# Reschedule of the hidden-row transposes among the first q/k projections on the tensor engine in `project`

A Trainium2 kernel in raw Bass, reviewed for correctness before it was run.

## The reference

~~~python
import jax
import jax.numpy as jnp
from jax import lax
import numpy as np
D_MODEL = 1024
BATCH = 1
SEQ = 128
DEPTH = 1
DEC_BATCH = 1
DEC_SEQ = 1024
PAST_LEN = 128
GRID_W = 64
MIX_W = D_MODEL
GLA_WIDTH = 512
GLA_HEADS = 4
GLA_DK = 64
GLA_DV = 128
GLA_LORA = 16
GLA_GATE_NORM = 16.0
GLA_CHUNK = 64
SWA_WIDTH = 512
SWA_HEAD_DIM = 64
SWA_HEADS = 8
SWA_KV_HEADS = 2
SWA_GROUP = 4
WINDOW = 128
ATTN_BLOCK = 128
ROPE_BASE = 10000.0
N_EXPERTS = 64
TOP_K = 8
N_EXPERT_GROUPS = 8
TOPK_GROUPS = 4
EXPERT_FF = 128
SHARED_FF = 256
ROUTED_SCALE = 2.5
EPS = 1e-6
IN_SIZES = (256, 256, 512, 512, 32, 512, 128, 128)
IN_COLS = 2336
kernel_name = "hybrid_gla_swa_moe_diffusion_step"
def rms_norm(x, g):
    xf = x.astype(jnp.float32)
    y = xf * lax.rsqrt(jnp.mean(xf * xf, axis=-1, keepdims=True) + EPS)
    return (y * g.astype(jnp.float32)).astype(x.dtype)
def adaln_params(cond, w_ada, b_ada):
    mod = jax.nn.silu(cond) @ w_ada + b_ada
    return [m[:, None, :] for m in jnp.split(mod, 6, axis=-1)]
def modulate(xn, shift, scale):
    return xn * (1 + scale) + shift
def split_cols(h):
    offs = np.cumsum(IN_SIZES)[:-1].tolist()
    return jnp.split(h, offs, axis=-1)
def axial_rope(x):
    t = x.shape[1]
    rows = t // GRID_W
    row = jnp.repeat(jnp.arange(rows), GRID_W)
    col = jnp.tile(jnp.arange(GRID_W), rows)
    half = SWA_HEAD_DIM // 2
    quarter = half // 2
    inv_freq = ROPE_BASE ** (-jnp.arange(quarter, dtype=jnp.float32) / quarter)
    def rot(xa, pos):
        ang = pos.astype(jnp.float32)[:, None] * inv_freq[None, :]
        cos = jnp.cos(ang)[None, :, None, :]
        sin = jnp.sin(ang)[None, :, None, :]
        x1, x2 = xa[..., :quarter], xa[..., quarter:]
        return jnp.concatenate([x1 * cos - x2 * sin, x1 * sin + x2 * cos], axis=-1)
    xf = x.astype(jnp.float32)
    out = jnp.concatenate([rot(xf[..., :half], row), rot(xf[..., half:], col)], axis=-1)
    return out.astype(x.dtype)
def sink_softmax(scores, sink, mask=None):
    if mask is not None:
        scores = jnp.where(mask, scores, -jnp.inf)
    m = jnp.maximum(jnp.max(scores, axis=-1, keepdims=True), sink)
    p = jnp.exp(scores - m)
    return p / (jnp.sum(p, axis=-1, keepdims=True) + jnp.exp(sink - m))
def gla_chunked(q, k, v, log_a, s0):
    b, t, h, dk = q.shape
    dv = v.shape[-1]
    n = t // GLA_CHUNK
    def to_chunks(z):
        return z.astype(jnp.float32).reshape(b, n, GLA_CHUNK, h, z.shape[-1]).transpose(1, 0, 3, 2, 4)
    causal = jnp.tril(jnp.ones((GLA_CHUNK, GLA_CHUNK), dtype=bool))
    def step(s, inp):
        qc, kc, vc, ac = inp
        cum = jnp.cumsum(ac, axis=2)
        o_inter = jnp.einsum('bhtk,bhkv->bhtv', qc * jnp.exp(cum), s)
        diff = cum[:, :, :, None, :] - cum[:, :, None, :, :]
        decay = jnp.exp(jnp.where(causal[None, None, :, :, None], diff, -jnp.inf))
        att = jnp.einsum('bhtk,bhsk,bhtsk->bhts', qc, kc, decay)
        o_intra = jnp.einsum('bhts,bhsv->bhtv', att, vc)
        last = cum[:, :, -1:, :]
        s_new = jnp.exp(last[:, :, 0, :, None]) * s + jnp.einsum(
            'bhsk,bhsv->bhkv', kc * jnp.exp(last - cum), vc)
        return s_new, o_inter + o_intra
    s_fin, o = lax.scan(step, s0.astype(jnp.float32),
                        (to_chunks(q), to_chunks(k), to_chunks(v), to_chunks(log_a)))
    o = o.transpose(1, 0, 3, 2, 4).reshape(b, t, h, dv)
    return o, s_fin
def gla_branch(q, k, v, g, lora, s0_f, s0_b, wa_f, ba_f, wa_b, ba_b, norm_g):
    b, t, _ = q.shape
    q = q.reshape(b, t, GLA_HEADS, GLA_DK) * (GLA_DK ** -0.5)
    k = k.reshape(b, t, GLA_HEADS, GLA_DK)
    v = v.reshape(b, t, GLA_HEADS, GLA_DV)
    lora_f, lora_b = jnp.split(lora, 2, axis=-1)
    def log_gate(z, wa, ba):
        pre = (z @ wa + ba).astype(jnp.float32)
        return (jax.nn.log_sigmoid(pre) / GLA_GATE_NORM).reshape(b, t, GLA_HEADS, GLA_DK)
    la_f = log_gate(lora_f, wa_f, ba_f)
    la_b = log_gate(lora_b, wa_b, ba_b)
    o_f, s_f = gla_chunked(q, k, v, la_f, s0_f)
    flip = lambda z: jnp.flip(z, axis=1)
    o_b, s_b = gla_chunked(flip(q), flip(k), flip(v), flip(la_b), s0_b)
    o = rms_norm(o_f + flip(o_b), norm_g)
    gate = jax.nn.silu(g.reshape(b, t, GLA_HEADS, GLA_DV).astype(jnp.float32))
    out = (o * gate).reshape(b, t, GLA_WIDTH).astype(g.dtype)
    return out, s_f.astype(v.dtype), s_b.astype(v.dtype)
def context_attention(q, k, v, sink):
    b, t = q.shape[:2]
    nb = t // ATTN_BLOCK
    qb = q.reshape(b, nb, ATTN_BLOCK, SWA_KV_HEADS, SWA_GROUP, SWA_HEAD_DIM).transpose(1, 0, 2, 3, 4, 5)
    sink_b = sink.astype(jnp.float32).reshape(SWA_KV_HEADS, SWA_GROUP)[None, :, :, None, None]
    scale = SWA_HEAD_DIM ** -0.5
    def one_block(qi):
        s = jnp.einsum('bqkgd,bskd->bkgqs', qi, k, preferred_element_type=jnp.float32) * scale
        p = sink_softmax(s, sink_b)
        return jnp.einsum('bkgqs,bskd->bqkgd', p.astype(v.dtype), v)
    o = lax.map(one_block, qb)
    return o.transpose(1, 0, 2, 3, 4, 5).reshape(b, t, SWA_WIDTH)
def latent_attention(q, k, v, k_ctx, v_ctx, sink):
    b, t = q.shape[:2]
    nb = t // ATTN_BLOCK
    lc = k_ctx.shape[1]
    qb = q.reshape(b, nb, ATTN_BLOCK, SWA_KV_HEADS, SWA_GROUP, SWA_HEAD_DIM)
    pad = ((0, 0), (ATTN_BLOCK, ATTN_BLOCK), (0, 0), (0, 0))
    kb = jnp.pad(k, pad).reshape(b, nb + 2, ATTN_BLOCK, SWA_KV_HEADS, SWA_HEAD_DIM)
    vb = jnp.pad(v, pad).reshape(b, nb + 2, ATTN_BLOCK, SWA_KV_HEADS, SWA_HEAD_DIM)
    kwin = jnp.concatenate([kb[:, :-2], kb[:, 1:-1], kb[:, 2:]], axis=2)
    vwin = jnp.concatenate([vb[:, :-2], vb[:, 1:-1], vb[:, 2:]], axis=2)
    blk = jnp.arange(nb)
    t_abs = blk[:, None] * ATTN_BLOCK + jnp.arange(ATTN_BLOCK)[None, :]
    s_abs = blk[:, None] * ATTN_BLOCK - ATTN_BLOCK + jnp.arange(3 * ATTN_BLOCK)[None, :]
    band = ((jnp.abs(t_abs[:, :, None] - s_abs[:, None, :]) <= WINDOW)
            & (s_abs[:, None, :] >= 0) & (s_abs[:, None, :] < t))
    mask = jnp.concatenate([jnp.ones((nb, ATTN_BLOCK, lc), dtype=bool), band], axis=-1)
    mask = mask[None, :, None, None, :, :]
    scale = SWA_HEAD_DIM ** -0.5
    s_ctx = jnp.einsum('bnqkgd,bskd->bnkgqs', qb, k_ctx, preferred_element_type=jnp.float32)
    s_band = jnp.einsum('bnqkgd,bnskd->bnkgqs', qb, kwin, preferred_element_type=jnp.float32)
    scores = jnp.concatenate([s_ctx, s_band], axis=-1) * scale
    sink_b = sink.astype(jnp.float32).reshape(SWA_KV_HEADS, SWA_GROUP)[None, None, :, :, None, None]
    p = sink_softmax(scores, sink_b, mask).astype(v.dtype)
    o = (jnp.einsum('bnkgqs,bskd->bnqkgd', p[..., :lc], v_ctx)
         + jnp.einsum('bnkgqs,bnskd->bnqkgd', p[..., lc:], vwin))
    return o.reshape(b, t, SWA_WIDTH)
def moe(x, router_w, router_bias, wg, wu, wd, swg, swu, swd):
    b, t, d = x.shape
    xt = x.reshape(b * t, d)
    scores = jax.nn.sigmoid((xt @ router_w).astype(jnp.float32))
    sel = scores + router_bias.astype(jnp.float32)
    grouped = sel.reshape(b * t, N_EXPERT_GROUPS, N_EXPERTS // N_EXPERT_GROUPS)
    group_score = jnp.sum(lax.top_k(grouped, 2)[0], axis=-1)
    _, top_groups = lax.top_k(group_score, TOPK_GROUPS)
    gmask = jnp.any(top_groups[..., None] == jnp.arange(N_EXPERT_GROUPS), axis=-2)
    emask = jnp.repeat(gmask, N_EXPERTS // N_EXPERT_GROUPS, axis=-1)
    _, idx = lax.top_k(jnp.where(emask, sel, -jnp.inf), TOP_K)
    w = jnp.take_along_axis(scores, idx, axis=-1)
    w = w / jnp.sum(w, axis=-1, keepdims=True) * ROUTED_SCALE
    gates = jnp.sum((idx[..., None] == jnp.arange(N_EXPERTS)).astype(jnp.float32) * w[..., None], axis=-2)
    h = jax.nn.silu(jnp.einsum('td,edf->tef', xt, wg)) * jnp.einsum('td,edf->tef', xt, wu)
    routed = jnp.einsum('tef,efd->td', h * gates[..., None].astype(h.dtype), wd)
    shared = (jax.nn.silu(xt @ swg) * (xt @ swu)) @ swd
    return (routed + shared).reshape(b, t, d)
def setup_inputs(seed: int = 0) -> dict:
    key = jax.random.key(seed)
    ks = jax.random.split(key, 32)
    L, D = DEPTH, D_MODEL
    def nrm(k, shape, scale):
        return jax.random.normal(k, shape, jnp.float32) * scale
    return {
        "x_prompt": nrm(ks[0], (BATCH, SEQ, D), 1.0),
        "x_sample": nrm(ks[1], (DEC_BATCH, DEC_SEQ, D), 1.0),
        "c": nrm(ks[2], (DEC_BATCH, D), 1.0),
        "cache_swa_k": nrm(ks[3], (DEC_BATCH, L, PAST_LEN, SWA_KV_HEADS, SWA_HEAD_DIM), 1.0),
        "cache_swa_v": nrm(ks[4], (DEC_BATCH, L, PAST_LEN, SWA_KV_HEADS, SWA_HEAD_DIM), 1.0),
        "state_gla_fwd": nrm(ks[5], (DEC_BATCH, L, GLA_HEADS, GLA_DK, GLA_DV), 0.5),
        "state_gla_bwd": nrm(ks[6], (DEC_BATCH, L, GLA_HEADS, GLA_DK, GLA_DV), 0.5),
        "c_ctx": nrm(ks[7], (D,), 1.0),
        "w_ada": nrm(ks[8], (L, D, 6 * D), 0.5 * D ** -0.5),
        "b_ada": nrm(ks[9], (L, 6 * D), 0.02),
        "norm_attn_g": 1.0 + nrm(ks[10], (L, D), 0.05),
        "norm_ffn_g": 1.0 + nrm(ks[11], (L, D), 0.05),
        "w_in": nrm(ks[12], (L, D, IN_COLS), D ** -0.5),
        "gla_wa_f": nrm(ks[13], (L, GLA_LORA, GLA_HEADS * GLA_DK), GLA_LORA ** -0.5),
        "gla_ba_f": nrm(ks[14], (L, GLA_HEADS * GLA_DK), 0.1),
        "gla_wa_b": nrm(ks[15], (L, GLA_LORA, GLA_HEADS * GLA_DK), GLA_LORA ** -0.5),
        "gla_ba_b": nrm(ks[16], (L, GLA_HEADS * GLA_DK), 0.1),
        "gla_norm_g": 1.0 + nrm(ks[17], (L, GLA_DV), 0.05),
        "swa_sink": nrm(ks[18], (L, SWA_HEADS), 0.5),
        "w_out": nrm(ks[19], (L, MIX_W, D), MIX_W ** -0.5),
        "router_w": nrm(ks[20], (L, D, N_EXPERTS), D ** -0.5),
        "router_bias": nrm(ks[21], (L, N_EXPERTS), 0.01),
        "exp_w_gate": nrm(ks[22], (L, N_EXPERTS, D, EXPERT_FF), D ** -0.5),
        "exp_w_up": nrm(ks[23], (L, N_EXPERTS, D, EXPERT_FF), D ** -0.5),
        "exp_w_down": nrm(ks[24], (L, N_EXPERTS, EXPERT_FF, D), EXPERT_FF ** -0.5),
        "sh_w_gate": nrm(ks[25], (L, D, SHARED_FF), D ** -0.5),
        "sh_w_up": nrm(ks[26], (L, D, SHARED_FF), D ** -0.5),
        "sh_w_down": nrm(ks[27], (L, SHARED_FF, D), SHARED_FF ** -0.5),
        "final_norm_g": 1.0 + nrm(ks[28], (D,), 0.05),
    }
def reference(x_prompt, x_sample, c, cache_swa_k, cache_swa_v, state_gla_fwd, state_gla_bwd,
              c_ctx, w_ada, b_ada, norm_attn_g, norm_ffn_g, w_in, gla_wa_f, gla_ba_f,
              gla_wa_b, gla_ba_b, gla_norm_g, swa_sink, w_out, router_w, router_bias,
              exp_w_gate, exp_w_up, exp_w_down, sh_w_gate, sh_w_up, sh_w_down, final_norm_g):
    xc = x_prompt
    xl = x_sample
    new_k, new_v, new_sf, new_sb = [], [], [], []
    for l in range(DEPTH):
        gla_p = (gla_wa_f[l], gla_ba_f[l], gla_wa_b[l], gla_ba_b[l], gla_norm_g[l])
        moe_p = (router_w[l], router_bias[l], exp_w_gate[l], exp_w_up[l], exp_w_down[l],
                 sh_w_gate[l], sh_w_up[l], sh_w_down[l])
        b, t, _ = xc.shape
        sh1, sc1, g1, sh2, sc2, g2 = adaln_params(c_ctx[None, :], w_ada[l], b_ada[l])
        h = modulate(rms_norm(xc, norm_attn_g[l]), sh1, sc1)
        q_g, k_g, v_g, g_g, lora, q_s, k_s, v_s = split_cols(h @ w_in[l])
        s_zero = jnp.zeros((b, GLA_HEADS, GLA_DK, GLA_DV), jnp.float32)
        gla_out, s_f, s_b = gla_branch(q_g, k_g, v_g, g_g, lora, s_zero, s_zero, *gla_p)
        kc = k_s.reshape(b, t, SWA_KV_HEADS, SWA_HEAD_DIM)
        vc = v_s.reshape(b, t, SWA_KV_HEADS, SWA_HEAD_DIM)
        attn_out = context_attention(q_s.reshape(b, t, SWA_HEADS, SWA_HEAD_DIM), kc, vc, swa_sink[l])
        xc = xc + g1 * (jnp.concatenate([gla_out, attn_out], axis=-1) @ w_out[l])
        xc = xc + g2 * moe(modulate(rms_norm(xc, norm_ffn_g[l]), sh2, sc2), *moe_p)
        new_k.append(kc)
        new_v.append(vc)
        new_sf.append(s_f)
        new_sb.append(s_b)
        b, t, _ = xl.shape
        sh1, sc1, g1, sh2, sc2, g2 = adaln_params(c, w_ada[l], b_ada[l])
        h = modulate(rms_norm(xl, norm_attn_g[l]), sh1, sc1)
        q_g, k_g, v_g, g_g, lora, q_s, k_s, v_s = split_cols(h @ w_in[l])
        gla_out, _, _ = gla_branch(q_g, k_g, v_g, g_g, lora,
                                   state_gla_fwd[:, l], state_gla_bwd[:, l], *gla_p)
        ql = axial_rope(q_s.reshape(b, t, SWA_HEADS, SWA_HEAD_DIM))
        kl = axial_rope(k_s.reshape(b, t, SWA_KV_HEADS, SWA_HEAD_DIM))
        vl = v_s.reshape(b, t, SWA_KV_HEADS, SWA_HEAD_DIM)
        attn_out = latent_attention(ql, kl, vl, cache_swa_k[:, l], cache_swa_v[:, l], swa_sink[l])
        xl = xl + g1 * (jnp.concatenate([gla_out, attn_out], axis=-1) @ w_out[l])
        xl = xl + g2 * moe(modulate(rms_norm(xl, norm_ffn_g[l]), sh2, sc2), *moe_p)
    y_prompt = rms_norm(xc, final_norm_g)
    y_sample = rms_norm(xl, final_norm_g)
    new_cache_swa_k = jnp.stack(new_k, axis=1)
    new_cache_swa_v = jnp.stack(new_v, axis=1)
    new_state_gla_fwd = jnp.stack(new_sf, axis=1)
    new_state_gla_bwd = jnp.stack(new_sb, axis=1)
    return (y_prompt, y_sample, new_cache_swa_k, new_cache_swa_v, new_state_gla_fwd, new_state_gla_bwd)
_drawn_inputs = setup_inputs
def setup_inputs(seed=0):
    import zlib
    import numpy as np
    out = dict(_drawn_inputs(seed))
    spreads = {}
    factors = {'state_gla_fwd': 8.0, 'state_gla_bwd': 8.0, 'gla_norm_g': 2.678, 'swa_sink': 8.0}
    for name, (base, spread) in spreads.items():
        noise = np.random.default_rng([zlib.crc32(name.encode()), seed]).standard_normal(out[name].shape)
        drawn = base * np.exp(spread * noise) if base else spread * noise
        out[name] = jnp.asarray(drawn.astype(out[name].dtype))
    for name, factor in factors.items():
        out[name] = (out[name] * factor).astype(out[name].dtype)
    return out
~~~

## The kernel before

This version passed the check below.

Parts that the change does not touch are left out, as marked.

~~~python
from contextlib import ExitStack
import concourse.bass as bass
from concourse import mybir
F32 = mybir.dt.float32
BF16 = mybir.dt.bfloat16
I32 = mybir.dt.int32
ALU = mybir.AluOpType
ACT = mybir.ActivationFunctionType
AX = mybir.AxisListType
P = 128
D = 1024
KD = D // P
NT = 9
T = NT * P
EPS = 1e-6
HEADS = 4
DK, DV = 64, 128
FF = 128
FS = 256
NE = 64
TOPK = 8
C_QK, C_VG, C_GG, C_LORA, C_QS, C_KV = (0, 512), (512, 512), (1024, 512), (1536, 32), (1568, 512), (2080, 256)
V_CTX, V_C, V_NA, V_NF, V_BADA, V_BAF, V_BAB, V_ROWS = 0, 8, 16, 24, 32, 80, 82, 84
VG_EARLY = 3
QS_KEPT = 3
def cond_of(t):
    return 0 if t == 0 else 1
def project(nc, dram, keep):
    with ExitStack() as ctx:
        def sb(name, shape, dt=F32):
            return ctx.enter_context(nc.sbuf_tensor(name, shape, dt))
        def sem(name):
            return nc.alloc_semaphore(name)
        vec = sb("vec", [V_ROWS, P])
        condT = sb("condZ", [P, KD, 32])
        modA1 = sb("modA1", [P, KD, 2])
        row = [keep["gg"][:, NT - 2 + i, :] for i in range(2)]
        slots = [sb(f"wring{i}", [P, KD, 512]) for i in range(3)]
        slots.append(keep["late"][:].rearrange("p (j n) -> p j n", n=512))
        wlora = sb("wlora", [P, KD, 32])
        normg = sb("normg", [P, P])
        NX = 3
        xin = keep["mix"][:, NT * 512:NT * 512 + NX * D].rearrange("p (i n) -> p i n", n=D)
        junk = keep["mix"][:, NT * 512 + NX * D:NT * 512 + (NX + 1) * D]
        xn = sb("xn", [P, 2, D])
        ssq = sb("ssq", [P, NT])
        std = sb("std", [P, NT])
        rstd = sb("rstd", [P, NT])
        hT = keep["hT"]
        psA = ctx.enter_context(nc.psum_tensor("psA", [P, 512], F32))
        psT = ctx.enter_context(nc.psum_tensor("psT", [P, 2, D], F32))
        NB = 3
        psP = ctx.enter_context(nc.psum_tensor("psP", [P, NB, 512], F32))
        modps = psA[:, 0:96].rearrange("p (c k) -> p c k", k=2)
        vecps = psA[:, 128:128 + V_ROWS]
        vec_in, ident_in, x_in = sem("vec_in"), sem("ident_in"), [sem(f"x_in{i}") for i in range(NX)]
        ada_done, row_kept, row_turned = sem("ada_done"), sem("ada_row_kept"), sem("ada_row_turned")
        vecT_done, vec_cols, cond_done = sem("vecT_done"), sem("vec_cols"), sem("cond_done")
        modA_done, mod_cols = sem("modA_done"), sem("mod_cols")
        ssq_done, std_done, rstd_done, xn_done = sem("ssq_done"), sem("std_done"), sem("rstd_done"), sem("xn_done")
        xT_done, hT_act, hT_dve = sem("xT_done"), sem("hT_act"), sem("hT_dve")
        proj_done, evac_act, evac_dve = sem("proj_done"), sem("evac_act"), sem("evac_dve")
        normg_in, gg_scaled, gg_out = sem("normg_in"), sem("gg_scaled"), sem("gg_out")
        wab_zero, later_in = sem("wab_zeroed"), sem("later_in")
        cond_zero, fold_done = sem("cond_zeroed"), sem("fold_done")
        w_ada = dram["w_ada"].rearrange("(j p) n -> p j n", p=P)
        w_in = dram["w_in"].rearrange("(j p) n -> p j n", p=P)
        ITEMS = [("ada", 0), ("ada", 1), ("ada", 2), ("ada", 3), ("qk", 0), ("lora", 0), ("gg", 0), ("vg", 0), ("vg", 1)]
        item_in = [sem(f"w_in_{kind}{i}") for kind, i in ITEMS]
        weights = [slots[0][:], slots[1][:], slots[2][:], slots[3], slots[0][:], wlora[:], slots[1][:],
                   keep["late_half"](0), keep["late_half"](1)]
        columns = [None, None, None, None, C_QK, C_LORA, C_GG, (C_VG[0], 256), (C_VG[0] + 256, 256)]
        outs = [("qk", m, g) for g in range(3) for m in range(4)] + [("lora", 0, g) for g in range(3)]
        outs += [("gg", 0, t) for t in range(NT)] + [("vg", half, t) for half in range(2) for t in range(VG_EARLY)]
        def dest(kind, m, t):
            if kind == "qk":
                return keep["qkT"][:, m, t * 384:(t + 1) * 384]
            if kind == "lora":
                return keep["loraT"][:, t * 384:(t + 1) * 384]
            if kind == "vg":
                return keep["vg"][:, t, m * 256:m * 256 + 256]
            return keep["gg"][:, t, :]
        def source(kind, k):
            if kind == "lora":
                return psP[:, k % NB, 0:384]
            return psP[:, k % NB, 0:{"qk": 384, "vg": 256, "gg": 512}[kind]]
        def by_act(k):
            return outs[k][0] == "gg" or k % 2 == 0
        def evacs_before(k, act):
            return sum(1 for i in range(k) if by_act(i) == act)
        block = ctx.enter_context(nc.Block())
        @block.sync
        def _(sp):
            sp.dma_start(vec[:], dram["vectors"]).then_inc(vec_in, 16)
            sp.dma_start(keep["ident"][:], dram["ident"]).then_inc(ident_in, 16)
            for n, (kind, what) in enumerate(ITEMS):
                if n in (4, 6):
                    sp.wait_ge(ada_done, n // 2 - 1)
                if n == 7:
                    sp.wait_ge(ada_done, 4)
                c0, cn = (what * 512, 512) if kind == "ada" else columns[n]
                src = w_ada if kind == "ada" else w_in
                sp.dma_start(weights[n], src[:, :, c0:c0 + cn]).then_inc(item_in[n], 16)
                if n == 1:
                    for t in range(NX):
                        sp.dma_start(xin[:, t, :], dram["x"](t)).then_inc(x_in[t], 16)
                if n == 5:
                    for t in range(NX, NT):
                        sp.wait_ge(xn_done, t - NX + 1)
                        sp.dma_start(xin[:, t % NX, :], dram["x"](t)).then_inc(x_in[t % NX], 16)
                    sp.dma_start(normg[:], dram["gla_norm_g"].to_broadcast([P, P])).then_inc(normg_in, 16)
            sp.wait_ge(wab_zero, 1)
            for strip in range(4):
                sp.dma_start(keep["wab"][32 * strip:32 * strip + 16, 0:256], dram["gla_wa_f"]).then_inc(later_in, 16)
                sp.dma_start(keep["wab"][32 * strip + 16:32 * strip + 32, 256:512], dram["gla_wa_b"]).then_inc(later_in, 16)
            sp.dma_start(keep["gla_mask"][:], dram["gla_mask"]).then_inc(later_in, 16)
            sp.dma_start(keep["S0"][:, 0:2, :], dram["state_f"].rearrange("(m p) v -> p m v", p=P)).then_inc(later_in, 16)
            sp.dma_start(keep["S0"][:, 2:4, :], dram["state_b"].rearrange("(m p) v -> p m v", p=P)).then_inc(later_in, 16)
            sp.dma_start(keep["ck"][:], dram["cache_k"]).then_inc(later_in, 16)
            sp.dma_start(keep["rope"][:], dram["rope"]).then_inc(later_in, 16)
            sp.dma_start(keep["sink"][:], dram["sink"].to_broadcast([P, 8])).then_inc(later_in, 16)
            for t in range(NT):
                sp.wait_ge(gg_scaled, t + 1)
                sp.dma_start(dram["gg_rows"][t * P:(t + 1) * P, :], keep["gg"][:, t, :]).then_inc(gg_out, 16)
            sp.wait_ge(later_in, 16 * 14)
            sp.wait_ge(gg_out, 16 * NT)
        @block.gpsimd
        def _(pool):
            pool.wait_ge(normg_in, 16)
            for t in range(NT):
                k = outs.index(("gg", 0, t))
                pool.wait_ge(evac_act, evacs_before(k + 1, True))
                g3 = keep["gg"][:, t, :].rearrange("p (h v) -> p h v", h=HEADS)
                pool.tensor_tensor(g3, g3, normg[:].unsqueeze(1).to_broadcast([P, HEADS, DV]), ALU.mult).then_inc(gg_scaled, 1)
        @block.tensor
        def _(pe):
            pe.wait_ge(vec_in, 16)
            pe.wait_ge(ident_in, 16)
            pe.transpose(vecps, vec[:], keep["ident"][0:V_ROWS, 0:V_ROWS]).then_inc(vecT_done, 1)
            def ada(n, i):
                pe.wait_ge(item_in[n], 16)
                if i >= 2:
                    pe.wait_ge(row_kept, i - 1)
                for j in range(KD):
                    strip = slice(32 * (j % 4), 32 * (j % 4) + 32)
                    last = pe.matmul(psT[strip, i % 2, 0:512], condT[:, j, :], weights[n][:, j, :],
                                     start=(j < 4), stop=(j >= 4))
                last.then_inc(ada_done, 1)
            def turn_row(i):
                if i == 0:
                    pe.wait_ge(fold_done, 1)
                pe.wait_ge(row_kept, i + 1)
                for c in range(4):
                    last = pe.matmul(modps[:, 4 * i + c, :], row[i % 2][:, c * P:(c + 1) * P], keep["fold"][:], start=True, stop=True)
                last.then_inc(row_turned, 1)
            def xT(t):
                pe.wait_ge(xn_done, t + 1)
                if t >= 2:
                    pe.wait_ge(hT_act, t - 1)
                    pe.wait_ge(hT_dve, t - 1)
                for j in range(KD):
                    last = pe.transpose(psT[:, t % 2, j * P:(j + 1) * P], xn[:, t % 2, j * P:(j + 1) * P], keep["ident"][:])
                last.then_inc(xT_done, 1)
            TURNED_BEFORE = {0: range(5), 1: (5, 6), 2: (7, 8)}
            k = 0
            for n, (kind, what) in enumerate(ITEMS):
                if kind == "ada":
                    if n == 0:
                        pe.wait_ge(cond_done, 1)
                    ada(n, what)
                    if what % 4:
                        turn_row(what - 1)
                    if what == 3:
                        turn_row(what)
                    continue
                pe.wait_ge(item_in[n], 16)
                w = weights[n]
                for kk in range(k, len(outs)):
                    if outs[kk][0] != kind or (kind == "vg" and outs[kk][1] != what):
                        break
                    _, m, t = outs[kk]
                    for tile in TURNED_BEFORE.get(kk, ()):
                        xT(tile)
                    if kind == "qk":
                        pe.wait_ge(hT_act, 3 * t + 3)
                        pe.wait_ge(hT_dve, 3 * t + 3)
                    if kk >= NB:
                        a = by_act(kk - NB)
                        pe.wait_ge(evac_act if a else evac_dve, evacs_before(kk - NB + 1, a))
                    for j in range(KD):
                        bank = source(kind, kk)
                        if kind == "qk":
                            last = pe.matmul(bank, w[:, j, m * P:m * P + P],
                                             hT[:, j, t * 384:(t + 1) * 384], start=(j == 0), stop=(j == KD - 1))
                        elif kind == "lora":
                            last = pe.matmul(bank[32 * (j % 4):32 * (j % 4) + 32, :], w[:, j, 0:32],
                                             hT[:, j, t * 384:(t + 1) * 384], start=(j < 4), stop=(j >= 4))
                        else:
                            last = pe.matmul(bank, hT[:, j, t * P:(t + 1) * P],
                                             w[:, j, :], start=(j == 0), stop=(j == KD - 1))
                    last.then_inc(proj_done, 1)
                    k = kk + 1
        def scale_of(kind, m):
            return DK ** -0.5 if kind == "qk" and m < 2 else 1.0
        def hT_half(act, t):
            act.wait_ge(xT_done, t + 1)
            if t == 0:
                act.wait_ge(modA_done, 1)
            c = cond_of(t)
            for j in range(4, KD):
                last = act.activation(hT[:, j, t * P:(t + 1) * P], psT[:, t % 2, j * P:(j + 1) * P], ACT.Identity,
                                      scale=modA1[:, j, c:c + 1], bias=keep["mod"][:, j, c:c + 1])
            last.then_inc(hT_act, 1)
        @block.scalar
        def _(act):
            act.wait_ge(vec_cols, 2)
            act.wait_ge(cond_zero, 1)
            act.activation(condT[:, :, 0:2].rearrange("p j k -> p k j"),
                           keep["vcol"][:, 0:16].rearrange("p (k j) -> p k j", k=2), ACT.Silu).then_inc(cond_done, 1)
            act.wait_ge(cond_done, 1)
            act.activation(keep["condT"][:], condT[:, :, 0:2], ACT.Copy)
            for t in range(NT):
                act.wait_ge(x_in[t % NX], 16 * (t // NX + 1))
                if t >= 1:
                    act.wait_ge(ssq_done, t)
                act.activation(junk[:], xin[:, t % NX, :], ACT.Square, accum_out=ssq[:, t:t + 1]).then_inc(ssq_done, 1)
                act.wait_ge(ssq_done, t + 1)
                act.activation(std[:, t:t + 1], ssq[:, t:t + 1], ACT.Sqrt, scale=1.0 / D,
                               bias=keep["eps"][:]).then_inc(std_done, 1)
                if t >= 2:
                    hT_half(act, t - 2)
            hT_half(act, NT - 2)
            hT_half(act, NT - 1)
            for k, (kind, m, t) in enumerate(outs):
                if by_act(k):
                    act.wait_ge(proj_done, k + 1)
                    act.activation(dest(kind, m, t), source(kind, k), ACT.Silu if kind == "gg" else ACT.Copy,
                                   scale=scale_of(kind, m)).then_inc(evac_act, 1)
        @block.vector
        def _(dve):
            dve.memset(condT[:], 0.0).then_inc(cond_zero, 1)
            dve.memset(keep["wab"][:], 0.0).then_inc(wab_zero, 1)
            dve.memset(keep["eps"][:], EPS).then_inc(vec_cols, 1)
            dve.wait_ge(ident_in, 16)
            dve.tensor_reduce(keep["fold"][:], keep["ident"][:].rearrange("p (s k) -> p k s", k=32)[:, 0:2, :], AX.X,
                              ALU.add).then_inc(fold_done, 1)
            dve.wait_ge(vecT_done, 1)
            dve.tensor_copy(keep["vcol"][:], vecps).then_inc(vec_cols, 1)
            def norm(t):
                dve.wait_ge(std_done, t + 1)
                dve.reciprocal(rstd[:, t:t + 1], std[:, t:t + 1]).then_inc(rstd_done, 1)
                dve.wait_ge(rstd_done, t + 1)
                if t >= 2:
                    dve.wait_ge(xT_done, t - 1)
                dve.tensor_scalar(xn[:, t % 2, :], xin[:, t % NX, :], rstd[:, t:t + 1], None, ALU.mult).then_inc(xn_done, 1)
            def hT_low(t):
                dve.wait_ge(xT_done, t + 1)
                c = cond_of(t)
                for j in range(4):
                    last = dve.tensor_scalar(hT[:, j, t * P:(t + 1) * P], psT[:, t % 2, j * P:(j + 1) * P],
                                             modA1[:, j, c:c + 1], keep["mod"][:, j, c:c + 1], ALU.mult, ALU.add)
                last.then_inc(hT_dve, 1)
            def keep_row(i):
                dve.wait_ge(ada_done, i + 1)
                if i >= 2:
                    dve.wait_ge(row_turned, i - 1)
                dve.tensor_copy(row[i % 2][:], psT[:, i % 2, 0:512]).then_inc(row_kept, 1)
            norm(0)
            norm(1)
            for i in range(4):
                keep_row(i)
            dve.wait_ge(row_turned, 4)
            dve.wait_ge(vec_cols, 2)
            bada = keep["vcol"][:, V_BADA:V_BADA + 48]
            dve.tensor_tensor(keep["mod"][:, 0:16, :], modps[:, 0:16, :],
                              bada[:, 0:16].unsqueeze(2).to_broadcast([P, 16, 2]), ALU.add).then_inc(mod_cols, 1)
            dve.wait_ge(mod_cols, 1)
            dve.scalar_tensor_tensor(out=modA1[:], in0=keep["mod"][:, 8:16, :], scalar=1.0,
                                     in1=keep["vcol"][:, V_NA:V_NA + 8].unsqueeze(2).to_broadcast([P, KD, 2]),
                                     op0=ALU.add, op1=ALU.mult).then_inc(modA_done, 1)
            dve.wait_ge(modA_done, 1)
            for t in range(2, NT):
                norm(t)
                hT_low(t - 2)
            hT_low(NT - 2)
            hT_low(NT - 1)
            for k, (kind, m, t) in enumerate(outs):
                if not by_act(k):
                    dve.wait_ge(proj_done, k + 1)
                    dve.tensor_scalar(dest(kind, m, t), source(kind, k), scale_of(kind, m), None,
                                      ALU.mult).then_inc(evac_dve, 1)
def linear_attention(nc, dram, keep):
    with ExitStack() as ctx:
        def sb(name, shape, dt=F32):
            return ctx.enter_context(nc.sbuf_tensor(name, shape, dt))
        def ps(name, shape):
            return ctx.enter_context(nc.psum_tensor(name, shape, F32))
        def sem(name):
            return nc.alloc_semaphore(name)
        G = 3
        W = G * P
        NG = NT // G
        UNITS = [(g, m) for g in range(NG) for m in (0, 2, 1, 3)]
        NU = len(UNITS)
        CAP = 80.0 * 16.0
        ORDER = (4, 5, 3, 6, 2, 7, 1, 8)
        FILL = [("vg", half, t) for g in (1, 2) for half in range(2) for t in range(g * G, g * G + G)]
        FILL += [("qs", half, t) for half in range(2) for t in range(NT)] + [("kv", 0, t) for t in range(NT)]
        NF = len(FILL)
        VG_DONE = (0, 2 * G, 4 * G)
        staged = [k for k, (kind, half, t) in enumerate(FILL) if kind == "qs" and t >= QS_KEPT]
        NST = 3
        PER_UNIT = (3, 3, 2, 3, 3, 3, 2, 3, 3, 3, 2)
        START_FILL = 6
        wab, mask, S0, hT = keep["wab"], keep["gla_mask"], keep["S0"], keep["hT"]
        restart = sb("restart", [P, W])
        lg = sb("lg", [P, W])
        ng = sb("ng", [P, W])
        st = sb("qs_stage", [P, NST, 256])
        nba = sb("nba", [P, 4])
        off = sb("gla_off", [P, 2, 3, G])
        cum = sb("cum", [P, 2, W])
        fac = [sb(f"fac{i}", [P, 7, W]) for i in range(2)]
        (F64, F32L, F16, FQD, FKD, FQI, FKS) = range(7)
        pr = sb("pr", [P, 4, W])
        kz = [sb(f"kz{i}", [P, 3, W]) for i in range(2)]
        ksT = sb("ksT", [P, W])
        ks = sb("ks", [P, G, P])
        qi12 = sb("qi", [P, 2, T])
        qi = [qi12[:, 0, :], qi12[:, 1, :], keep["qkT"][:, 0, :], keep["qkT"][:, 1, :]]
        elast = sb("elast", [P, 4, NT])
        at0 = (NT + QS_KEPT) * 512
        AT = [keep["mix"][:, at0 + m * 2 * W:at0 + (m + 1) * 2 * W].rearrange("p (i h n) -> p i h n", i=G, h=2) for m in range(4)]
        S = keep["mix"][:, 0:4 * T].rearrange("p (m t v) -> p m t v", m=4, v=P)
        ps_pre = ps("ps_pre", [P, 512])
        ps_a = ps("ps_a", [P, 2, 512])
        ps_td = ps("ps_td", [P, 2, 512])
        ps_t, ps_d = ps_td[:, 0, :], ps_td[:, 1, :]
        ps_o = ps("ps_o", [P, 512])
        ps_f = ps("ps_f", [P, 2, 512])
        ps_i = [bank[:, :, 0:2 * DV].rearrange("p h (m v) -> p h m v", v=DV) for bank in (ps_a, ps_td)]
        def fill_bank(k):
            return ps_f[:, k % 2, 0:256]
        def o_bank(t):
            return ps_pre if t == NT - 2 else ps_o
        zeroed = sem("gla_zeroed")
        qs_in, kv_in = [sem(f"w_in_qs{i}") for i in range(2)], sem("w_in_kv")
        fill_done, fill_kept = sem("fill_done"), sem("fill_kept")
        qs_out, kv_out = [sem(f"qs_out{i}") for i in range(NST)], sem("kv_out_done")
        pre_done, pre_read, soft_done, la_done, cum_done, dif_done = (
            sem("pre_done"), sem("pre_read"), sem("soft_done"), sem("la_done"), sem("cum_done"), sem("dif_done"))
        nba_done, key_done, qi_done = sem("nba_done"), sem("key_done"), sem("qi_done")
        act_step, dve_step = sem("gla_act_step"), sem("gla_dve_step")
        fac_done, prod_done = sem("fac_done"), sem("prod_done")
        score_done, kst_done, at_done, ks_done = sem("score_done"), sem("kst_done"), sem("at_done"), sem("ks_done")
        delta_done, s_done, pv_done, intra_done = sem("delta_done"), sem("s_done"), sem("pv_done"), sem("intra_done")
        rec_done, inter_done, osum_done = sem("rec_done"), sem("inter_done"), sem("osum_done")
        state_out = sem("state_out")
        def halves(ap, b):
            v = ap.rearrange("p (n h b) -> p n h b", h=2, b=b)
            return v[:, :, 0, :], v[:, :, 1, :]
        def sides(ap, b, m):
            lo, hi = halves(ap, b)
            return (hi, lo) if m < 2 else (lo, hi)
# ... lines 365 to 747 left out
def window_attention(nc, dram, keep):
    with ExitStack() as ctx:
        def sb(name, shape, dt=F32):
            return ctx.enter_context(nc.sbuf_tensor(name, shape, dt))
        def ps(name, shape):
            return ctx.enter_context(nc.psum_tensor(name, shape, F32))
        def sem(name):
            return nc.alloc_semaphore(name)
        NH, HD = 8, 64
        ITEMS, RING, FIRST = 8, 3, 16
        SLOTS = 10
        SCALE = HD ** -0.5
# ... lines 760 to 765 left out
        NQ = 2
        qT = [sb(f"qT{i}", [P, 4, P]) for i in range(NQ)]
        NP_ = 4
# ... lines 769 to 800 left out
        STEPS = [(t, g * 4 + r) for t in range(NT) for r in range(4) for g in range(2)]
# ... lines 802 to 875 left out
        def _(pe):
# ... lines 877 to 949 left out
            N = len(STEPS) // 2
# ... lines 951 to 973 left out
        def _(act):
# ... lines 975 to 1006 left out
            N = len(STEPS) // 2
# ... lines 1008 to 1030 left out
        def _(dve):
# ... lines 1032 to 1070 left out
            N = len(STEPS) // 2
# ... lines 1072 to 1089 left out
HALF = P // 2
NBMAX = 104
TAB = NBMAX + 4
SUM_ROWS = T + P
NOWHERE = 1 << 20
def out_and_route(nc, dram, keep):
    with ExitStack() as ctx:
        def sb(name, shape, dt=F32):
            return ctx.enter_context(nc.sbuf_tensor(name, shape, dt))
        def ps(name, shape):
            return ctx.enter_context(nc.psum_tensor(name, shape, F32))
        def sem(name):
            return nc.alloc_semaphore(name)
        GE = 8
# ... lines 1104 to 1133 left out
        M = sb("r_M", [P, NT, NE])
# ... lines 1135 to 1182 left out
        QUARTERS = [(w, c, q) for w in range(4) for c in range(2) for q in range(2)]
# ... lines 1184 to 1605 left out
def experts(nc, dram, keep):
    with ExitStack() as ctx:
        def sb(name, shape, dt=F32):
            return ctx.enter_context(nc.sbuf_tensor(name, shape, dt))
        def ps(name, shape):
            return ctx.enter_context(nc.psum_tensor(name, shape, F32))
        def sem(name):
            return nc.alloc_semaphore(name)
        NW = 8
        AHEAD = 4
        FOURS = NBMAX // 4
# ... lines 1617 to 1851 left out
def combine(nc, dram, keep):
    with ExitStack() as ctx:
        def sb(name, shape, dt=F32):
            return ctx.enter_context(nc.sbuf_tensor(name, shape, dt))
        def sem(name):
            return nc.alloc_semaphore(name)
        H = D // 2
        NS = 4
        NB = 6
# ... lines 1861 to 1868 left out
        ps_r = [ctx.enter_context(nc.psum_tensor(f"ps_r7_{i}", [P, 512], F32)) for i in range(2)]
# ... lines 1870 to 1944 left out
def program(nc, dram):
    with ExitStack() as ctx:
        def sb(name, shape, dt=F32):
            return ctx.enter_context(nc.sbuf_tensor(name, shape, dt))
# ... lines 1949 to 1956 left out
        dram["gg_rows"] = nc.dram_tensor("gg_rows", (T, 512), F32, kind="Internal").ap()
        dram["qs_rows"] = nc.dram_tensor("qs_rows", (T, 512), F32, kind="Internal").ap()
        dram["h2"] = nc.dram_tensor("h2_rows", (T, D), F32, kind="Internal").ap()
        dram["y"] = [nc.dram_tensor(f"sum_rows{i}", (2 * SUM_ROWS, D), F32, kind="Internal").ap() for i in range(2)]
# ... lines 1961 to 1963 left out
        with ExitStack() as mixer:
            def sb(name, shape, dt=F32):
                return mixer.enter_context(nc.sbuf_tensor(name, shape, dt))
# ... lines 1967 to 1969 left out
            with ExitStack() as inner:
                def sb(name, shape, dt=F32):
                    return inner.enter_context(nc.sbuf_tensor(name, shape, dt))
# ... lines 1973 to 1982 left out
                with nc.sbuf_tensor("hT", [P, KD, T], F32) as hT, nc.sbuf_tensor("late", [P, 2 * KD * 256], F32) as late:
# ... lines 1984 to 1988 left out
            with ExitStack() as late:
                def sb(name, shape, dt=F32):
                    return late.enter_context(nc.sbuf_tensor(name, shape, dt))
# ... lines 1992 to 1996 left out
                with nc.sbuf_tensor("h2T", [P, KD, T], F32) as h2T:
# ... lines 1998 to 2026 left out
def kernel(**inputs):
# ... lines 2028 to 2054 left out
    dram = {n: nc.dram_tensor("in_" + n, x.shape, mybir.dt.from_np(x.dtype), kind="ExternalInput").ap() for n, x in host.items()}
    dram["x"] = lambda t: dram["xp"] if t == 0 else dram["xs"][(t - 1) * P:t * P, :]
    for n, s in outs:
        dram[n] = nc.dram_tensor("out_" + n, s, F32, kind="ExternalOutput").ap()
# ... lines 2059 to 2064 left out
~~~

## The change

The tensor engine used to turn five row tiles before the first q/k projection and the other four before the next two. The new `TURNED_BEFORE` turns only tiles 0 to 2, which the first column group needs, before output 0. It then turns one tile before each of outputs 1 to 6. The aim is to start projecting sooner and to fill the tensor engine's waits for normalised rows with matmuls, while each group's tiles are still turned before that group is projected.

~~~diff
--- before.py
+++ after.py
@@ -160,9 +160,9 @@
                     pe.wait_ge(hT_dve, t - 1)
                 for j in range(KD):
                     last = pe.transpose(psT[:, t % 2, j * P:(j + 1) * P], xn[:, t % 2, j * P:(j + 1) * P], keep["ident"][:])
                 last.then_inc(xT_done, 1)
-            TURNED_BEFORE = {0: range(5), 1: (5, 6), 2: (7, 8)}
+            TURNED_BEFORE = {0: (0, 1, 2), 1: (3,), 2: (4,), 3: (5,), 4: (6,), 5: (7,), 6: (8,)}
             k = 0
             for n, (kind, what) in enumerate(ITEMS):
                 if kind == "ada":
                     if n == 0:
~~~

## The check

The check is the build for the chip, then a run in the instruction-level simulator with its race detector on. The run must end, and the outputs must be finite and agree with the reference within bounds. The ways it can end:

A. it passes
B. a data race: two accesses to the same memory (SBUF, PSUM or DRAM) that nothing orders, a PSUM bank conflict among them
C. a semaphore race: a wait that different increments can meet, or an increment or clear that is not ordered with a wait and can change what the wait sees
D. deadlock or hang: instructions wait on each other for ever, whether the build finds the cycle, the simulator stops, or the run times out
E. NaN or inf turns up in an output or on the way
F. wrong values: finite, but they differ from the reference by more than the check allows
G. a read of memory that was never written or still holds another tile's data, or an access out of bounds
H. the build refuses the kernel: no space, an operand or instruction that the hardware rules do not allow, or a check of the builder such as low-precision accumulation
I. the chip stops the program with an error

## The review, before the run

The edit only changes the tensor engine's program order, so the main risk is a wait placed ahead of the work that would release it.

**Tiles before use.** `outs` has q/k outputs 0–3 for group 0, 4–7 for group 1 and 8–11 for group 2. The wait `pe.wait_ge(hT_act, 3 * t + 3)` needs 3, 6 and 9 tiles. The new table has turned tiles 0–2 before output 0, 0–6 before output 4 and 0–8 before output 6. Every tile is turned once and in order. Safe.

**`psT` halves.** `xT(t)` waits for `hT_act` and `hT_dve` to reach t-1, so the previous user of half t % 2 has been read. The ada rows in `psT` are released by `row_kept` through `turn_row(3)`. Safe.

**`xn` and `xin`.** `norm(t)` waits for `xT_done` to reach t-1, and the reloads wait for `xn_done`. Unchanged and ordered.

**PSUM.** `psA` takes one bank, `psT` four and `psP` three. Transposes and projections use different banks, so interleaving them adds no bank conflict and disturbs no accumulation group.

**The `psP` ring against the evacuations.** This place deserves the least trust. `NB = 3`, so from output 3 on the tensor engine runs `pe.wait_ge(evac_act if a else evac_dve, evacs_before(kk - NB + 1, a))`. At output 3, `kk - NB` is 0 and `by_act(0)` is true, so the wait is `evac_act >= 1`.

ACT is the only engine that increments `evac_act`, in its last loop, `for k, (kind, m, t) in enumerate(outs)`. In program order that loop comes after the whole tile loop and after `hT_half(act, NT - 2)` and `hT_half(act, NT - 1)`. The first evacuation therefore needs `xT_done >= 9`. DVE has the same shape: its evacuations follow `hT_low(NT - 1)`.

Tracing the new order:
- Output 0: tiles 0–2 are turned and `xT_done` reaches 3. `hT_half(2)` and `hT_low(2)` run in their t = 4 trips. `norm(4)` needs only `xT_done >= 3`. The matmuls run.
- Output 1: `xT(3)`, then the matmuls. Output 2: `xT(4)`, then the matmuls. All three `psP` banks are now full.
- Output 3: `xT(5)` brings `xT_done` to 6. The `hT` waits for 3 are met. The tensor engine then waits for `evac_act >= 1`.
- ACT in trip t = 8 finishes the square and the square root, then enters `hT_half(6)` and waits for `xT_done >= 7`.
- DVE passes `norm(7)` (needs 6) and `hT_low(5)` (needs 6). In `norm(8)` it then waits for `xT_done >= 7`.
- `xT(6)`, which would give the seventh increment, sits before output 4, behind the tensor engine's wait.

The tensor engine waits for ACT and ACT waits for the tensor engine. GpSimd waits on `evac_act` for the gg tiles. SP stops at `gg_scaled`. No other increment can reach `evac_act` or `xT_done`.

The old table turned all nine tiles before output 2, the last output that needs no evacuation. So tiles 6, 7 and 8 must be turned before output 3's ring wait. The new table puts them before outputs 4, 5 and 6.

**Other failures.** No wait was removed, each moved `xT` and each output keeps its own waits as checked above, and no buffer, shape, dtype or numeric step changed, so races, NaN, wrong values and a refused build have no new source. No semaphore gains an increment or a waiter, so thresholds remain unambiguous. The cycle depends on program order and counts, not on timing, so it closes on every run.

Chances: A 2%, B 1%, C 1%, D 94%, E 0.5%, F 0.5%, G 0.5%, H 0.3%, I 0.2%.

Forecast: D.

## The result

The version deadlocked.

~~~text
DeadlockException: Deadlock detected!
simulate(): machine quiescent with 70 timeline(s) still parked — deadlock:
  core 0 I-121: parked on SemWait { wait: SyncWait { sync_type: semaphore, id: 121, ant_name: Some("evac_act"), wait_mode: sem_ge_imm, wait_value: Some(9), wait_reg: None }, receive_overhead_ns: 35 }
  core 0 I-123: parked on DeviceAcquire { device: Engine { engine: Pool, component: WAIT_STAGE }, role: OTHER, parts: DeviceParts { mask: 65535, mode: 0 } }
  core 0 I-125: parked on DeviceAcquire { device: Engine { engine: Pool, component: WAIT_STAGE }, role: OTHER, parts: DeviceParts { mask: 65535, mode: 0 } }
  core 0 I-127: parked on DeviceAcquire { device: Engine { engine: Pool, component: WAIT_STAGE }, role: OTHER, parts: DeviceParts { mask: 65535, mode: 0 } }
  core 0 I-129: parked on DeviceAcquire { device: Engine { engine: Pool, component: WAIT_STAGE }, role: OTHER, parts: DeviceParts { mask: 65535, mode: 0 } }
  core 0 I-131: parked on DeviceAcquire { device: Engine { engine: Pool, component: WAIT_STAGE }, role: OTHER, parts: DeviceParts { mask: 65535, mode: 0 } }
  core 0 I-133: parked on DeviceAcquire { device: Engine { engine: Pool, component: WAIT_STAGE }, role: OTHER, parts: DeviceParts { mask: 65535, mode: 0 } }
  core 0 I-135: parked on DeviceAcquire { device: Engine { engine: Pool, component: WAIT_STAGE }, role: OTHER, parts: DeviceParts { mask: 65535, mode: 0 } }
  core 0 I-137: parked on DeviceAcquire { device: Engine { engine: Pool, component: WAIT_STAGE }, role: OTHER, parts: DeviceParts { mask: 65535, mode: 0 } }
  core 0 I-299: parked on DeviceAcquire { device: Engine { engine: PE, component: WAIT_STAGE }, role: OTHER, parts: DeviceParts { mask: 65535, mode: 0 } }
  core 0 I-299: parked on SemWait { wait: SyncWait { sync_type: semaphore, id: 121, ant_name: Some("evac_act"), wait_mode: sem_ge_imm, wait_value: Some(1), wait_reg: None }, receive_overhead_ns: 29 }
  core 0 I-300: parked on DeviceAcquire { device: Engine { engine: PE, component: WAIT_STAGE }, role: OTHER, parts: DeviceParts { mask: 65535, mode: 0 } }
  core 0 I-301: parked on DeviceAcquire { device: Engine { engine: PE, component: WAIT_STAGE }, role: OTHER, parts: DeviceParts { mask: 65535, mode: 0 } }
  core 0 I-302: parked on DeviceAcquire { device: Engine { engine: PE, component: WAIT_STAGE }, role: OTHER, parts: DeviceParts { mask: 65535, mode: 0 } }
  core 0 I-303: parked on DeviceAcquire { device: Engine { engine: PE, component: WAIT_STAGE }, role: OTHER, parts: DeviceParts { mask: 65535, mode: 0 } }
[cut]
~~~

## The repair

A later version passed the same check. Against the failing version:

~~~diff
--- before.py
+++ after.py
@@ -155,19 +155,19 @@
                 last.then_inc(row_turned, 1)
             def xT(t):
                 pe.wait_ge(xn_done, t + 1)
                 if t >= 2:
                     pe.wait_ge(hT_act, t - 1)
                     pe.wait_ge(hT_dve, t - 1)
                 for j in range(KD):
                     last = pe.transpose(psT[:, t % 2, j * P:(j + 1) * P], xn[:, t % 2, j * P:(j + 1) * P], keep["ident"][:])
                 last.then_inc(xT_done, 1)
-            TURNED_BEFORE = {0: (0, 1, 2), 1: (3,), 2: (4,), 3: (5,), 4: (6,), 5: (7,), 6: (8,)}
+            TURNED_BEFORE = {0: (0, 1, 2), 1: (3, 4), 2: (5, 6), 3: (7,), 4: (8,)}
             k = 0
             for n, (kind, what) in enumerate(ITEMS):
                 if kind == "ada":
                     if n == 0:
                         pe.wait_ge(cond_done, 1)
                     ada(n, what)
                     if what % 4:
                         turn_row(what - 1)
                     if what == 3:
@@ -223,25 +223,29 @@
                 act.wait_ge(x_in[t % NX], 16 * (t // NX + 1))
                 if t >= 1:
                     act.wait_ge(ssq_done, t)
                 act.activation(junk[:], xin[:, t % NX, :], ACT.Square, accum_out=ssq[:, t:t + 1]).then_inc(ssq_done, 1)
                 act.wait_ge(ssq_done, t + 1)
                 act.activation(std[:, t:t + 1], ssq[:, t:t + 1], ACT.Sqrt, scale=1.0 / D,
                                bias=keep["eps"][:]).then_inc(std_done, 1)
                 if t >= 2:
                     hT_half(act, t - 2)
+            def keep_out(k):
+                kind, m, t = outs[k]
+                act.wait_ge(proj_done, k + 1)
+                act.activation(dest(kind, m, t), source(kind, k), ACT.Silu if kind == "gg" else ACT.Copy,
+                               scale=scale_of(kind, m)).then_inc(evac_act, 1)
+            keep_out(0)
             hT_half(act, NT - 2)
             hT_half(act, NT - 1)
-            for k, (kind, m, t) in enumerate(outs):
+            for k in range(1, len(outs)):
                 if by_act(k):
-                    act.wait_ge(proj_done, k + 1)
-                    act.activation(dest(kind, m, t), source(kind, k), ACT.Silu if kind == "gg" else ACT.Copy,
-                                   scale=scale_of(kind, m)).then_inc(evac_act, 1)
+                    keep_out(k)
         @block.vector
         def _(dve):
             dve.memset(condT[:], 0.0).then_inc(cond_zero, 1)
             dve.memset(keep["wab"][:], 0.0).then_inc(wab_zero, 1)
             dve.memset(keep["eps"][:], EPS).then_inc(vec_cols, 1)
             dve.wait_ge(ident_in, 16)
             dve.tensor_reduce(keep["fold"][:], keep["ident"][:].rearrange("p (s k) -> p k s", k=32)[:, 0:2, :], AX.X,
                               ALU.add).then_inc(fold_done, 1)
             dve.wait_ge(vecT_done, 1)
@@ -276,25 +280,29 @@
                               bada[:, 0:16].unsqueeze(2).to_broadcast([P, 16, 2]), ALU.add).then_inc(mod_cols, 1)
             dve.wait_ge(mod_cols, 1)
             dve.scalar_tensor_tensor(out=modA1[:], in0=keep["mod"][:, 8:16, :], scalar=1.0,
                                      in1=keep["vcol"][:, V_NA:V_NA + 8].unsqueeze(2).to_broadcast([P, KD, 2]),
                                      op0=ALU.add, op1=ALU.mult).then_inc(modA_done, 1)
             dve.wait_ge(modA_done, 1)
             for t in range(2, NT):
                 norm(t)
                 hT_low(t - 2)
+            def keep_out(k):
+                kind, m, t = outs[k]
+                dve.wait_ge(proj_done, k + 1)
+                dve.tensor_scalar(dest(kind, m, t), source(kind, k), scale_of(kind, m), None,
+                                  ALU.mult).then_inc(evac_dve, 1)
             hT_low(NT - 2)
+            keep_out(1)
             hT_low(NT - 1)
-            for k, (kind, m, t) in enumerate(outs):
+            for k in range(2, len(outs)):
                 if not by_act(k):
-                    dve.wait_ge(proj_done, k + 1)
-                    dve.tensor_scalar(dest(kind, m, t), source(kind, k), scale_of(kind, m), None,
-                                      ALU.mult).then_inc(evac_dve, 1)
+                    keep_out(k)
 def linear_attention(nc, dram, keep):
     with ExitStack() as ctx:
         def sb(name, shape, dt=F32):
             return ctx.enter_context(nc.sbuf_tensor(name, shape, dt))
         def ps(name, shape):
             return ctx.enter_context(nc.psum_tensor(name, shape, F32))
         def sem(name):
             return nc.alloc_semaphore(name)
         G = 3
~~~

## Which parts matter

Each of these was run through the same check:

- only the part of the repair at lines 164 to 164 (from `TURNED_BEFORE = {0: (0, 1, 2), 1: (3,), 2: (4,), 3: (5,), 4: (6,), 5: `) of the failing version: deadlocked, as before
- only the part of the repair at lines 232 to 238 (from `hT_half(act, NT - 2)`) of the failing version: deadlocked, as before
- only the part of the repair at lines 285 to 291 (from `hT_low(NT - 2)`) of the failing version: deadlocked, as before
- the repair without its part at lines 164 to 164 (from `TURNED_BEFORE = {0: (0, 1, 2), 1: (3,), 2: (4,), 3: (5,), 4: (6,), 5: `) of the failing version: deadlocked, as before
- the repair without its part at lines 232 to 238 (from `hT_half(act, NT - 2)`) of the failing version: deadlocked, as before
- the repair without its part at lines 285 to 291 (from `hT_low(NT - 2)`) of the failing version: passed the check

## Why

The fault is the new table `TURNED_BEFORE = {0: (0, 1, 2), 1: (3,), 2: (4,), 3: (5,), 4: (6,), 5: (7,), 6: (8,)}`, set against an evacuation order that it left alone.

**Code order.**
- The tensor engine runs each output's `xT(tile)` calls first, then the ring wait `pe.wait_ge(evac_act if a else evac_dve, evacs_before(kk - NB + 1, a))`, then the matmuls. `NB` is 3, so output 3 is the first to wait. It waits for bank 0, which `by_act(0)` gives to ACT, at value 1. `xT(5)` stands before that wait. `xT(6)`, `xT(7)` and `xT(8)` stand behind it.
- ACT runs `hT_half(act, t - 2)` inside its tile loop, then `hT_half` of tiles 7 and 8, then its evacuation loop. That loop holds the only increments of `evac_act`, so the first one stands behind `hT_half` of tile 8, which needs `xT_done` at 9.

**The cycle.** The tensor engine stops at output 3 with `xT_done` at 6. ACT, in trip t = 8, finishes `Square` and `Sqrt`, then `hT_half` of tile 6 waits for 7. DVE, in `norm(8)`, waits for the same 7. The seventh increment lies behind the tensor engine's wait, and the increment that wait needs lies behind ACT's.

**The message.** The PE instruction I-299 is parked on `evac_act` with `wait_value: Some(1)`. In the tensor program that value occurs only at output 3, because output 5 asks for 2. I-121, next to instructions queued on Pool, asks for 9. That is `evacs_before(16, True)` for gg tile 0: eight even outputs from 0 to 14, plus output 15. The list is cut before any ACT or DVE line, so their places come from the code.

**The repair.** Two parts are needed, and each alone deadlocked.
- The table `{0: (0, 1, 2), 1: (3, 4), 2: (5, 6), 3: (7,), 4: (8,)}` puts eight tiles ahead of output 3's wait. ACT then leaves its tile loop, which needs 7. With this part alone, `xT_done` stops at 8 and ACT still waits for 9 in `hT_half(act, NT - 1)` before any evacuation.
- `keep_out(0)` before `hT_half(act, NT - 2)` moves the first `evac_act` increment ahead of tiles 7 and 8. With this part alone, `xT_done` stays at 6 and ACT never leaves trip t = 8.

Together they cure the cycle. ACT reaches `keep_out(0)` with seven tiles turned and output 0 projected, and `evac_act` becomes 1. The tensor engine computes output 3 and turns tile 8. Only then does output 4 reach its ring wait, for `evac_dve` at 1.

The DVE part, with `keep_out(1)`, is not needed: the repair without it passed. Tile 8 is turned before the wait on `evac_dve`, so the old DVE order can finish `hT_low(NT - 1)` and then evacuate output 1. Alone, or with only one of the other two parts, it left the deadlock.

Rewriting the loops as `range(1, len(outs))` and `range(2, len(outs))` only avoids evacuating the same output twice. Counts and order of evacuations per engine stay the same.

By the same counting, the repaired table with tile 8 also turned before output 3's ring wait should be free of this cycle with the old ACT and DVE order (not run). The evidence does not show whether either schedule is faster.

## On a chip

A chip would hang as well, because the waits close a cycle by program order and counts, whatever the timing; the Trainium skill's "Debugging Trainium Hangs" page lists an unsatisfiable set of semaphore waits as a cause of kernel hangs, ended by the runtime's timeout. This rests on that page and on the code; no chip run is shown.

## The review in hindsight

The review was right, and the run confirmed its wait and its value. The deciding step was to place the first `evac_act` increment in ACT's program: "In program order that loop comes after the whole tile loop", so the first evacuation needs `xT_done >= 9`. It then counted how many tiles stand before output 3's ring wait and found six.

Its stopping point, `evac_act >= 1` at output 3, is what the parked PE instruction I-299 shows. Its remark that GpSimd waits on `evac_act` fits the parked wait for 9.

One sentence is narrower than it sounds: "So tiles 6, 7 and 8 must be turned before output 3's ring wait." That holds only while ACT's program stays as it was. The repaired version passed with tile 8 still behind that wait, because ACT evacuates output 0 before it needs tiles 7 and 8. The forecast does not depend on this.

## What to carry to other kernels

When work is moved later on one engine in a hand-synchronised kernel, find every wait it now sits behind. For each, find, in the releasing engine's program order, everything that stands before the increment that wait needs; if any of that needs the moved work, directly or through another engine, the kernel deadlocks. With a ring of N buffers and outputs counted from 0, the first N outputs need no release, so work on the waiting engine that the engine evacuating output 0 needs before that evacuation has to stand before output N's wait, or that evacuation has to move earlier. Here the repaired table alone, and the moved evacuations without it, still deadlocked.
